# A change to a kernel

A Trainium2 kernel in Tile. Each change is traced through the code before it is run; then its result is given, and at the end why.

## The reference

~~~python
import jax, jax.numpy as jnp
from jax import lax
import numpy as np
D_MODEL = 1024
BATCH = 1
SEQ = 2048
DEPTH = 1
D_MIX = 2 * D_MODEL
D_MLSTM = D_MIX // 2
N_MLSTM_HEADS = 4
DV_HEAD = D_MLSTM // N_MLSTM_HEADS
DQK_HEAD = DV_HEAD // 2
D_QK = N_MLSTM_HEADS * DQK_HEAD
D_CONV = D_MIX - D_MLSTM
N_CONV_GROUPS = 16
CONV_WIDTH = 3
CHUNK = 64
EPS = 1e-6
SPLIT_SIZES = (D_QK, D_QK, D_MLSTM, D_MLSTM, D_MLSTM, N_MLSTM_HEADS, N_MLSTM_HEADS,
               D_CONV, D_CONV, D_CONV, D_CONV)
IN_COLS = 2 * D_QK + 3 * D_MLSTM + 2 * N_MLSTM_HEADS + 4 * D_CONV
kernel_name = "hymba_mlstm_shortconv_hybrid"
def _split_points():
    pts = []
    acc = 0
    for s in SPLIT_SIZES[:-1]:
        acc += s
        pts.append(acc)
    return tuple(pts)
def rms_norm(x, g):
    xf = x.astype(jnp.float32)
    y = xf * lax.rsqrt(jnp.mean(xf * xf, axis=-1, keepdims=True) + EPS)
    return (y * g.astype(jnp.float32)).astype(x.dtype)
def group_rms_norm(x, g, n_groups, out_dtype):
    shp = x.shape
    xf = x.astype(jnp.float32).reshape(shp[:-1] + (n_groups, shp[-1] // n_groups))
    xf = xf * lax.rsqrt(jnp.mean(xf * xf, axis=-1, keepdims=True) + EPS)
    return (xf.reshape(shp) * g.astype(jnp.float32)).astype(out_dtype)
def mlstm_chunkwise(q, k, v, log_i, log_f):
    B_, H_, S_, dk = q.shape
    dv = v.shape[-1]
    nc = S_ // CHUNK
    def to_chunks(t):
        t = t.reshape((B_, H_, nc, CHUNK) + t.shape[3:])
        return jnp.moveaxis(t, 2, 0)
    qc = to_chunks(q.astype(jnp.float32))
    kc = to_chunks(k.astype(jnp.float32))
    vc = to_chunks(v.astype(jnp.float32))
    lic = to_chunks(log_i)
    bc = lax.cumsum(to_chunks(log_f), axis=3)
    causal = jnp.tril(jnp.ones((CHUNK, CHUNK), dtype=bool))
    def step(carry, xs):
        C, n, m = carry
        qx, kx, vx, li, b = xs
        D = b[..., :, None] - b[..., None, :] + li[..., None, :]
        D = jnp.where(causal, D, -jnp.inf)
        inter = b + m[..., None]
        m_comb = jnp.maximum(inter, jnp.max(D, axis=-1))
        Dw = jnp.exp(D - m_comb[..., None])
        inter_w = jnp.exp(inter - m_comb)
        s = jnp.einsum('bhtd,bhsd->bhts', qx, kx) * Dw
        num = (jnp.einsum('bhts,bhsv->bhtv', s, vx)
               + inter_w[..., None] * jnp.einsum('bhtd,bhdv->bhtv', qx, C))
        den = jnp.sum(s, axis=-1) + inter_w * jnp.einsum('bhtd,bhd->bht', qx, n)
        h = num / jnp.maximum(jnp.abs(den), jnp.exp(-m_comb))[..., None]
        bL = b[..., -1]
        a = bL[..., None] - b + li
        m_new = jnp.maximum(bL + m, jnp.max(a, axis=-1))
        decay = jnp.exp(bL + m - m_new)
        w = jnp.exp(a - m_new[..., None])
        kw = kx * w[..., None]
        C_new = decay[..., None, None] * C + jnp.einsum('bhsd,bhsv->bhdv', kw, vx)
        n_new = decay[..., None] * n + jnp.sum(kw, axis=2)
        return (C_new, n_new, m_new), h
    init = (jnp.zeros((B_, H_, dk, dv), jnp.float32),
            jnp.zeros((B_, H_, dk), jnp.float32),
            jnp.zeros((B_, H_), jnp.float32))
    _, hs = lax.scan(step, init, (qc, kc, vc, lic, bc))
    return jnp.moveaxis(hs, 0, 2).reshape(B_, H_, S_, dv)
def causal_depthwise_conv(u, w):
    S_ = u.shape[1]
    up = jnp.pad(u, ((0, 0), (CONV_WIDTH - 1, 0), (0, 0)))
    y = w[0] * up[:, 0:S_]
    for j in range(1, CONV_WIDTH):
        y = y + w[j] * up[:, j:j + S_]
    return y
def hybrid_layer(x, g_pre, g_post, w_in, b_i, b_f, g_head, conv_w, g_conv, w_out):
    B_, S_, _ = x.shape
    h = rms_norm(x, g_pre)
    proj = jnp.einsum('bsd,de->bse', h, w_in)
    q, k, v, o, z_m, i_pre, f_pre, u, gate_b, gate_c, z_c = jnp.split(
        proj, _split_points(), axis=-1)
    def heads(t, dh):
        return t.reshape(B_, S_, N_MLSTM_HEADS, dh).transpose(0, 2, 1, 3)
    qh = heads(q, DQK_HEAD) * (DQK_HEAD ** -0.5)
    kh = heads(k, DQK_HEAD)
    vh = heads(v, DV_HEAD)
    log_i = (i_pre.astype(jnp.float32) + b_i.astype(jnp.float32)).transpose(0, 2, 1)
    log_f = jax.nn.log_sigmoid(
        f_pre.astype(jnp.float32) + b_f.astype(jnp.float32)).transpose(0, 2, 1)
    hm = mlstm_chunkwise(qh, kh, vh, log_i, log_f)
    hm = hm.transpose(0, 2, 1, 3).reshape(B_, S_, D_MLSTM)
    hm = group_rms_norm(hm, g_head, N_MLSTM_HEADS, x.dtype)
    y_m = jax.nn.silu(z_m) * jax.nn.sigmoid(o) * hm
    conv = causal_depthwise_conv(gate_c * u, conv_w)
    y_c = jax.nn.silu(z_c) * group_rms_norm(gate_b * conv, g_conv, N_CONV_GROUPS, x.dtype)
    mix = jnp.concatenate([y_m, y_c], axis=-1)
    out = jnp.einsum('bse,ed->bsd', mix, w_out)
    return x + rms_norm(out, g_post)
def setup_inputs(seed: int = 0) -> dict:
    key = jax.random.key(seed)
    ks = jax.random.split(key, 11)
    x = jax.random.normal(ks[0], (BATCH, SEQ, D_MODEL), jnp.float32)
    norm_pre = 1.0 + 0.02 * jax.random.normal(ks[1], (DEPTH, D_MODEL), jnp.float32)
    norm_post = 1.0 + 0.02 * jax.random.normal(ks[2], (DEPTH, D_MODEL), jnp.float32)
    w_in = jax.random.normal(ks[3], (DEPTH, D_MODEL, IN_COLS), jnp.float32) * (D_MODEL ** -0.5)
    b_igate = 0.1 * jax.random.normal(ks[4], (DEPTH, N_MLSTM_HEADS), jnp.float32)
    b_fgate = (jnp.linspace(3.0, 6.0, N_MLSTM_HEADS, dtype=jnp.float32)[None, :]
               + 0.1 * jax.random.normal(ks[5], (DEPTH, N_MLSTM_HEADS), jnp.float32))
    head_norm = 1.0 + 0.02 * jax.random.normal(ks[6], (DEPTH, D_MLSTM), jnp.float32)
    conv_w = jax.random.normal(ks[7], (DEPTH, CONV_WIDTH, D_CONV), jnp.float32) * (CONV_WIDTH ** -0.5)
    conv_norm = 1.0 + 0.02 * jax.random.normal(ks[8], (DEPTH, D_CONV), jnp.float32)
    w_out = jax.random.normal(ks[9], (DEPTH, D_MIX, D_MODEL), jnp.float32) * (D_MIX ** -0.5)
    return {"x": x, "norm_pre": norm_pre, "norm_post": norm_post, "w_in": w_in,
            "b_igate": b_igate, "b_fgate": b_fgate, "head_norm": head_norm,
            "conv_w": conv_w, "conv_norm": conv_norm, "w_out": w_out}
def reference(x, norm_pre, norm_post, w_in, b_igate, b_fgate, head_norm, conv_w, conv_norm, w_out):
    for l in range(DEPTH):
        x = hybrid_layer(x, norm_pre[l], norm_post[l], w_in[l], b_igate[l], b_fgate[l],
                         head_norm[l], conv_w[l], conv_norm[l], w_out[l])
    return x
_drawn_inputs = setup_inputs
def setup_inputs(seed=0):
    import zlib
    import numpy as np
    out = dict(_drawn_inputs(seed))
    spreads = {}
    factors = {'norm_post': 11.309, 'b_igate': 64.0, 'head_norm': 34.611, 'conv_norm': 21.082}
    for name, (base, spread) in spreads.items():
        noise = np.random.default_rng([zlib.crc32(name.encode()), seed]).standard_normal(out[name].shape)
        drawn = base * np.exp(spread * noise) if base else spread * noise
        out[name] = __import__('jax').numpy.asarray(drawn.astype(out[name].dtype))
    for name, factor in factors.items():
        out[name] = (out[name] * factor).astype(out[name].dtype)
    return out
~~~

## The kernel

This version passes the check below. Parts that the changes do not touch are left out, as marked.

~~~python
from collections import defaultdict
from contextlib import ExitStack
import concourse.bass as bass
import concourse.tile as tile
from concourse import mybir
from concourse.masks import make_identity
from concourse._compat import with_exitstack
F32 = mybir.dt.float32
F32R = mybir.dt.float32r
AF = mybir.ActivationFunctionType
ALU = mybir.AluOpType
PSUM = bass.MemoryType.PSUM
DRAM = bass.MemoryType.DRAM
P = 128
SEQ = 2048
DM = 1024
KT = DM // P
KH = KT // 2
NH = 4
DV = 256
HT = 1024
Q = 512
NC = HT // P
EPS = 1e-6
NEG = -1.0e30
VW = DV + 2
NPAIR = 32
NT = SEQ // P
NOUT = NT // 2
NG = NC // 2
SCALE = float(P) ** -0.5
NPROD = 7
NSTART = 2 * NPROD
PAIRS = (
# ... lines 35 to 38 left out
def pair_columns(kind, i):
    return {
        "qk": (i * P, 512 + i * P),
        "v": (1024 + i * DV, 1024 + i * DV + P),
        "oz": (2048 + i * P, 3072 + i * P),
        "uc": (4104 + i * P, 6152 + i * P),
        "bb": (5128 + 2 * i * P, 5128 + (2 * i + 1) * P),
        "zz": (7176 + 2 * i * P, 7176 + (2 * i + 1) * P),
    }[kind]
# ... lines 48 to 63 left out
):
    nc = tc.nc
    ENGINES = (nc.tensor.engine, nc.vector.engine, nc.scalar.engine, nc.gpsimd.engine, nc.sync.engine)
    traced = {}
    def in_order(start=False):
        ins = nc.cur_bb.bb.instructions
        n = traced.pop("n", 0)
        for i in ins[n:]:
# ... lines 72 to 74 left out
            if prev is not None and not start:
                tc.add_manual_dep(
# ... lines 77 to 81 left out
    const = ctx.enter_context(tc.tile_pool(name="const", bufs=1))
    dram = ctx.enter_context(tc.tile_pool(name="dram", bufs=1, space=DRAM))
    def scratch(name, shape):
        return [dram.tile(shape, F32, name=f"{name}{i}") for i in range(2)]
    y_scr = scratch("y_scr", [NC, 2, P, 4, P])
    h_scr = scratch("h_scr", [NH, NC, 2, P, P])
    g_scr = dram.tile([8, P, HT], F32, name="g_scr")
    graw_scr = scratch("graw_scr", [4, NH, HT])
    r_scr = dram.tile([HT], F32, name="r_scr")
# ... lines 91 to 95 left out
    rstd_scr = dram.tile([NC, P], F32, name="rstd_scr")
    hop_scr = dram.tile([NPROD, P, KH, Q], F32, name="hop_scr")
    w_scr = dram.tile([NPAIR, 4, P, Q], F32, name="w_scr")
    o_scr = scratch("o_scr", [8, P, HT])
    wo_scr = [dram.tile([NPROD, P, KH, Q], F32, name=f"wo_scr{i}") for i in range(2)]
    c_scr = dram.tile([NT, P, DM], F32, name="c_scr")
    eps = const.tile([P, 1], F32, name="eps")
    nc.vector.memset(eps, EPS)
    tiny = const.tile([P, 1], F32, name="tiny")
    nc.scalar.activation(tiny, eps, AF.Sqrt)
    ident = const.tile([P, P], F32, name="ident")
    make_identity(nc, ident)
    cmask = const.tile([P, P], F32, name="cmask")
# ... lines 109 to 113 left out
    zero = const.tile([P, P], F32, name="zero")
    nc.vector.memset(zero, 0.0)
    ones = const.tile([P, P], F32, name="ones")
    nc.vector.memset(ones, 1.0)
    mhalf = const.tile([P, 16], F32, name="mhalf")
    nc.vector.memset(mhalf, -0.5)
    gh = const.tile([P, KT], F32, name="gh")
    gc = const.tile([P, KT], F32, name="gc")
    gp = const.tile([P, KT], F32, name="gp")
    cw = const.tile([P, KT, 3], F32, name="cw")
    gb = const.tile([P, 2], F32, name="gb")
    halo = const.tile([P, KT, 2], F32, name="halo")
    nc.vector.memset(halo, 0.0)
    mcar = const.tile([NH, 1], F32, name="mcar")
    nc.vector.memset(mcar, 0.0)
    state = [const.tile([P, VW], F32, name=f"state{h}") for h in range(NH)]
    vH = const.tile([P, 2, VW], F32R, name="vH")
    vL = const.tile([P, 2, VW], F32R, name="vL")
# ... lines 132 to 135 left out
    rs = const.tile([P, NC], F32, name="rs")
    rs0 = const.tile([P, NC], F32, name="rs0")
    GW = 100
    wgt = const.tile([P, KT, GW], F32R, name="wgt")
    nc.vector.tensor_copy(wgt.rearrange("p k f -> p (k f)"), zero[:, 0:1].broadcast_to([P, KT * GW]))
    cpool = ctx.enter_context(tc.tile_pool(name="cpool", bufs=1, side="right"))
    wp = ctx.enter_context(tc.tile_pool(name="wp", bufs=5, side="right"))
    tpool = ctx.enter_context(tc.tile_pool(name="tpool", bufs=10))
    hpool = ctx.enter_context(tc.tile_pool(name="hpool", bufs=1, side="right"))
    sm = ctx.enter_context(tc.tile_pool(name="sm", bufs=2))
    rawp = ctx.enter_context(tc.tile_pool(name="rawp", bufs=9))
    pps = ctx.enter_context(tc.tile_pool(name="pps", bufs=4, space=PSUM))
    ps = ctx.enter_context(tc.tile_pool(name="ps", bufs=1, space=PSUM))
    def t5(name, dtype=F32):
        return tpool.tile([P, Q], dtype, tag="t5", name=name)
    def c4(tag, name, shape=None, dtype=F32):
        return cpool.tile(shape or [P, HT], dtype, tag=tag, name=name, bufs=2 if tag == "cv" else 1)
    def hop_tile(j, part, name, dtype=F32R):
        return hpool.tile([P, KH, Q], dtype, tag=f"h{j}{part}", name=name)
    def flat(t):
        return t.rearrange("p a b -> p (a b)")
    def split_h(dH, src):
        nc.scalar.copy(dH, src)
    def split_l(dH, dL, src):
        nc.vector.tensor_tensor(dL, src, dH.bitcast(F32), ALU.subtract)
    def split(dH, dL, src):
        split_h(dH, src)
        split_l(dH, dL, src)
    EVAC, WEIGHT, STORE, OTHER = range(4)
# ... lines 165 to 167 left out
    def on(slot, fn, level=OTHER):
        seq[0] += 1
        agenda[max(slot, clock[0])].append((level, seq[0], fn))
    def later(d, fn, level=OTHER):
        on(clock[0] + d, fn, level)
    def store(dst, src, d=1):
        later(d, lambda: nc.sync.dma_start(dst, src), STORE)
    def run_slot():
        while agenda[clock[0]]:
            agenda[clock[0]].sort(key=lambda e: e[:2])
            agenda[clock[0]].pop(0)[2]()
        clock[0] += 1
        in_order()
    hops = {}
# ... lines 182 to 184 left out
    TWO = [(0, 2 + c, j) for c, j in (
# ... lines 186 to 188 left out
    RAW = (0, None, None, 1, None, 3, None)
    SUM = (None, 2, 1, None, 0, None, 3)
    def y_quarter(pas, t, half):
        if pas == 0:
            return y_scr[t // NC][t % NC, half]
        src = o_scr[t // NC]
        return src[4 * half : 4 * half + 4, :, t % NC * P : (t % NC + 1) * P].rearrange("e p t -> p e t")
    def load_raw(key, src):
        t = rawp.tile([P, Q], F32, tag="raw", name="wraw")
        nc.sync.dma_start(t if len(src.shape) == 2 else t.rearrange("p (e t) -> p e t", t=P), src)
        wraw[key] = t
    def kept(hf, n):
        return hf == 1 and n > 1
    def sub(out_, a, b):
        nc.vector.tensor_tensor(out_, a, b, ALU.subtract)
    def w_load(i):
        hf, n, j = wseq[i]
        if kept(hf, n):
            load_raw((hf, n, j), wt[n, RAW[j]] if SUM[j] is None else w_scr[n, SUM[j]])
            return
        for q in ((0,), (2,), (3,), (1,), (), (), ())[j]:
            load_raw((hf, n, q), wt[n, q] if hf < 2 else y_quarter(hf - 2, 2 * n + q // 2, q % 2))
    def w_sum(i):
        hf, n, j = key = wseq[i]
# ... lines 213 to 215 left out
        A = {q: wraw.get((hf, n, q)) for q in range(4)}
# ... lines 217 to 219 left out
        if j == 1:
            t = rawp.tile([P, Q], F32, tag="raw", name="s3")
# ... lines 222 to 236 left out
    def w_high(i):
        W = wp.tile([P, 2, KH, P], F32R, tag="w", name="w")
        split_h(flat(W[:, 0]), wsrc[wseq[i]])
        wops[wseq[i]] = (W[:, 0], W[:, 1])
    def w_low(i):
        wH, wL = wops[wseq[i]]
        split_l(flat(wH), flat(wL), wsrc.pop(wseq[i]))
    def plan_weights():
        for i in range(len(wseq)):
            s = NSTART + i
            for d, fn in ((8, w_load), (3, w_low), (4, w_high), (5, w_sum)):
                on(s - d, lambda i=i, fn=fn: fn(i), WEIGHT)
    def mm_prod(bank, W, B, start, stop):
        (wH, wL), (bH, bL) = W, B
        for k in range(KH):
            first = start and k == 0
            kw = {} if start else {"skip_group_check": True}
            nc.tensor.matmul(bank, wH[:, k, :], bH[:, k, :], start=first, stop=False, **kw)
            nc.tensor.matmul(bank, wH[:, k, :], bL[:, k, :], start=False, stop=False, **kw)
            nc.tensor.matmul(bank, wL[:, k, :], bH[:, k, :], start=False, stop=stop and k == KH - 1, **kw)
    S = {}
    def seg(qd):
        return slice(Q * qd, Q * qd + Q)
    def in_sbuf(src, psum):
        if not psum:
            return src
        t = t5("cs")
        nc.scalar.copy(t, src)
        return t
    def turned(t, dst):
        def go():
            tr = t5("tr")
            nc.vector.transpose(tr, t)
            tr3 = tr.rearrange("p (c q) -> p c q", q=32)
            for i in range(4):
                store(dst[i], tr3[32 * i : 32 * i + 32])
        later(1, go)
    def take_qk(hf, h, ch, qd, src, psum):
        t = in_sbuf(src, psum)
        store(qk_scr[ch][hf][h][:, seg(qd)], t)
        if ch == 1:
            turned(t, kt_scr[hf][h][seg(qd)].rearrange("(c a) (i q) -> i a c q", a=32, q=32))
    def take_v(hf, h, ch, qd, src, psum):
        t = in_sbuf(src, psum)
        turned(t, v_scr[hf][h][seg(qd), ch * P : (ch + 1) * P].rearrange("(c a) (i q) -> i a c q", a=32, q=32))
    def sigmoid(src):
        dst = t5("sg")
        nc.scalar.activation(dst, src, AF.Sigmoid)
        return dst
    def take_oz(hf, e, ch, qd, src, psum):
        if ch == 0:
            S["so", qd] = sigmoid(src)
        else:
            def go():
                S["z", qd] = (src, sigmoid(src))
            later(1, go)
            if hf == 0:
                later(3, lambda: gate_oz(hf, e, qd))
            else:
                later(1, lambda: readout_load(e, qd))
                later(4, lambda: gate_oz(hf, e, qd))
    def readout_load(e, qd):
        t = S["h", qd] = t5("yh")
        h, dv = divmod(e, 2)
        nc.sync.dma_start(
            t.rearrange("p (c t) -> p c t", t=P),
            h_scr[1][h, 4 * qd : 4 * qd + 4, dv].rearrange("c p t -> p c t"))
    def gate_oz(hf, e, qd):
        so = S.pop(("so", qd))
        z, sz = S.pop(("z", qd))
        nc.vector.scalar_tensor_tensor(z, z, gh[:, e : e + 1], so, ALU.mult, ALU.mult)
        nc.vector.tensor_tensor(z, z, sz, ALU.mult)
        if hf:
            nc.vector.tensor_tensor(z, z, S.pop(("h", qd)), ALU.mult)
        store((g_scr, o_scr[1])[hf][e][:, seg(qd)], z)
    def take_uc(hf, j, ch, qd, src, psum):
# ... lines 313 to 316 left out
        elif qd == 0:
            a = S.pop(("uc", 0))
            cu = S["cu"] = c4("cu", "cu", [P, HT + 2])
            def go():
                nc.vector.tensor_copy(cu[:, 0:2], halo[:, j, :])
                nc.vector.tensor_tensor(cu[:, 2 : Q + 2], a, src, ALU.mult)
            later(1, go)
        else:
            cu = S["cu"]
            nc.vector.tensor_tensor(cu[:, Q + 2 : HT + 2], src, S.pop(("uc", 1)), ALU.mult)
            later(1, lambda: conv_0(j, cu))
    def conv_0(j, cu):
        cv = c4("cv", "cv")
        S["cv", j % 2] = cv
        nc.scalar.activation(cv, cu[:, 0:HT], AF.Copy, scale=cw[:, j, 0:1])
        nc.vector.tensor_copy(halo[:, j, :], cu[:, HT : HT + 2])
        for tap in (1, 2):
            later(tap, lambda tap=tap: nc.vector.scalar_tensor_tensor(
                cv, cu[:, tap : HT + tap], cw[:, j, tap : tap + 1], cv, ALU.mult, ALU.add))
    def take_bb(hf, g, ch, qd, src, psum):
        cv = S["cv", ch]
        if (ch, qd) == (0, 0):
            S["red"] = sm.tile([P, HT // 32], F32, tag="red", name="red", bufs=1)
        def mult():
            nc.vector.tensor_tensor(cv[:, seg(qd)], src, cv[:, seg(qd)], ALU.mult)
            later(1, square)
        def square():
            sq = t5("sq")
            nc.scalar.activation(sq, cv[:, seg(qd)], AF.Square)
            other = S.pop(("sq", qd), None)
            if other is None:
                S["sq", qd] = sq
            else:
                later(1, lambda: group_stat(g, qd, sq, other))
        if psum:
            mult()
        else:
            later(1, mult)
    def group_stat(g, qd, sq, other):
        red = S["red"][:, 16 * qd : 16 * qd + 16]
        nc.vector.tensor_tensor(sq, sq, other, ALU.add)
        nc.vector.transpose(other, sq)
        nc.vector.tensor_reduce(
            red, other.rearrange("p (j b) -> p j b", b=32), mybir.AxisListType.X, ALU.add)
        rstd(red, 1.0 / 64.0)
        later(3, lambda: group_norm(g, qd, red))
    def rstd(t, scale):
        nc.gpsimd.tensor_scalar(t, t, scale, EPS, ALU.mult, ALU.add)
        nc.gpsimd.tensor_tensor(t, t, mhalf[:, 0 : t.shape[-1]], ALU.pow)
    def group_norm(g, qd, red):
        bc = t5("bc")
        nc.vector.transpose(bc, red[:, :, None].broadcast_to([P, Q // 32, 32]))
        for ch in range(2):
            cv = S["cv", ch][:, seg(qd)]
            j = 2 * g + ch
            nc.vector.scalar_tensor_tensor(cv, cv, gc[:, j : j + 1], bc, ALU.mult, ALU.mult)
    def take_zz(hf, g, ch, qd, src, psum):
        def silu():
            sg = sigmoid(src)
            later(1, lambda: gate_zz(hf, g, ch, qd, src, sg))
        if psum:
            silu()
        else:
            later(1, silu)
    def gate_zz(hf, g, ch, qd, src, sg):
        cv = S["cv", ch][:, seg(qd)]
        nc.vector.tensor_tensor(sg, src, sg, ALU.mult)
        nc.vector.tensor_tensor(sg, sg, cv, ALU.mult)
        half, e = divmod(2 * g + ch, 4)
        store(
            y_scr[hf][4 * qd : 4 * qd + 4, half, :, e, :].rearrange("c p t -> p c t"),
            sg.rearrange("p (c t) -> p c t", t=P))
    TAKE = {"qk": take_qk, "v": take_v, "oz": take_oz, "uc": take_uc, "bb": take_bb, "zz": take_zz}
    def part_store(n, ch, qd, src, psum):
        store(c_scr[2 * n + ch][:, seg(qd)], in_sbuf(src, psum))
    def part_load(n, ch, qd):
        S["pc", ch, qd] = t5("pc")
        nc.sync.dma_start(S["pc", ch, qd], c_scr[2 * n + ch][:, seg(qd)])
    def row_take(n, ch, qd, src, psum):
        t = 2 * n + ch
        end = n == NOUT - 1
        o = S["ot", t, qd] = op.tile([P, Q], F32, tag="ot", name="ot", bufs=4)
        nc.vector.tensor_tensor(o, src, S.pop(("pc", ch, qd)), ALU.add)
        full = ("oss", t) in S
        if not full:
            S["oss", t] = op.tile([P, 2], F32, tag="oss", name="oss", bufs=4)
        ss = S["oss", t][:, qd : qd + 1]
        if full != end:
            S["xr", t] = op.tile([P, DM], F32, tag="xr", name="xr")
            nc.sync.dma_start(S["xr", t], x[t * P : (t + 1) * P, :])
        def square():
            nc.scalar.activation(t5("junk"), o, AF.Square, accum_out=ss)
        def scale():
            nc.vector.tensor_tensor(o, o, S["gpost"][:, seg(qd)], ALU.mult)
        if not end:
            later(1, square)
            later(2, scale)
            if full:
                later(1, lambda: row_rstd(t))
                later(3, lambda: row_out(t))
            return
        square()
        if full:
            row_rstd(t)
        scale()
        if (ch, qd) == (0, 1):
            row_out(t + 1)
            row_out(t)
    def row_rstd(t):
        a, b = (S["oss", t][:, qd : qd + 1] for qd in range(2))
        nc.gpsimd.tensor_tensor(a, a, b, ALU.add)
        rstd(a, 1.0 / DM)
    def row_out(t):
        xr, r = S.pop(("xr", t)), S.pop(("oss", t))[:, 0:1]
        for qd in (1, 0):
            o, dst = S.pop(("ot", t, qd)), out[t * P : (t + 1) * P, seg(qd)]
            nc.vector.scalar_tensor_tensor(o, o, r, xr[:, seg(qd)], ALU.mult, ALU.add)
            store(dst, o, 0 if t >= NT - 2 else 1)
    TAKE_OUT = (part_store, row_take)
    def bank_(name):
        return pps.tile([P, Q], F32, tag="pp", name=name)
    def products(hf, n, d_bank):
        bank = {}
        sb = {}
        def take(ch, qd, src, psum=False):
            if hf > 1:
                TAKE_OUT[hf - 2](n, ch, qd, src, psum)
            else:
                kind, i = PAIRS[n]
                TAKE[kind](hf, i, ch, qd, src, psum)
        def evac(j):
            if j == 0:
                bank["Y"] = bank_("uY")
                nc.scalar.copy(bank["Y"], bank["X"])
            elif j == 1:
                sb["p"] = t5("p")
                nc.scalar.copy(sb["p"], bank["D"])
            elif j == 2:
                sb["u"] = t5("u2")
                nc.scalar.copy(sb["u"], bank["Y"])
            elif j == 3:
                take(0, 0, bank["X"], True)
            elif j == 4:
                c = t5("c22")
                nc.vector.tensor_tensor(c, sb["p"], bank["Y"], ALU.add)
                take(1, 1, c)
            elif j == 5:
                c = t5("c21")
                nc.vector.tensor_tensor(c, sb["u"], bank["D"], ALU.add)
                take(1, 0, c)
            else:
                take(0, 1, bank["Y"], True)
        def step(j):
            if j < 2:
                bank["XD"[j]] = (bank_, d_bank)[j]("u" + "XD"[j])
            mm_prod(bank["XDYXYDY"[j]], wops.pop((hf, n, j)), hops[hf, j], j < 2, True)
            later(1, lambda: evac(j), EVAC)
            run_slot()
        return step
    def pair(hf, n):
        step = products(hf, n, bank_)
        for j in range(NPROD):
            step(j)
    def two_pairs():
        steps = {n: products(0, n, lambda name: ps.tile([P, Q], F32, tag="n", name=name, bufs=2)) for n in (2, 3)}
        for _, n, j in TWO:
            steps[n](j)
    def gate_weights():
        raw = S.pop("wg")
        for w in range(2):
            nc.scalar.copy(wgt[:, :, 64 * w : 64 * w + 4], raw[:, :, 4 * w : 4 * w + 4])
            nc.vector.tensor_tensor(
                wgt[:, :, 64 * w + 32 : 64 * w + 36], raw[:, :, 4 * w : 4 * w + 4],
                wgt[:, :, 64 * w : 64 * w + 4].bitcast(F32), ALU.subtract)
    def gate_proj(terms):
        bank = ps.tile([P, Q], F32, tag="n", name="gate", bufs=2)[:GW]
        todo = [(B, lo, k, o) for B, lo in terms for k in range(KH) for o in range(2)]
        for i, (B, lo, k, o) in enumerate(todo):
            nc.tensor.matmul(
                bank, wgt[:, lo * KH + k, :], B[o][:, k, :], start=i == 0, stop=i == len(todo) - 1)
        return bank
    def gate_take(hf, qd, bank):
        t = t5("graw")[0:GW]
        nc.scalar.copy(t, bank)
        for i in range(4):
            store(graw_scr[hf][i][:, seg(qd)], t[32 * i : 32 * i + NH])
    def plan_gates(hf, s, scaled):
        W32 = HT * NH // P
        wide = lambda a: a.rearrange("h (c q) -> (h c) q", q=W32)
        f, li, e, d, s2, pz = (
            sm.tile([P, W32], F32, tag="g" + n, name="g" + n, bufs=1) for n in ("f", "li", "e", "d", "s2", "p"))
        R = {}
        def load():
            R["raw"] = sm.tile([P, 4, W32], F32, tag="graw", name="graww", bufs=1)
            for i in range(4):
                nc.sync.dma_start(R["raw"][:, i], wide(graw_scr[hf][i]))
            if scaled:
                R["r"] = sm.tile([P, W32], F32, tag="gr", name="gr", bufs=1)
                for h in range(NH):
                    nc.sync.dma_start(R["r"][h * W32 : (h + 1) * W32], r_scr.rearrange("(c q) -> c q", q=W32))
        def combine():
            for w, t in enumerate((li, f)):
                hi, lo = R["raw"][:, 2 * w], R["raw"][:, 2 * w + 1]
                if scaled:
                    nc.vector.tensor_tensor(t, hi, lo, ALU.add)
                    nc.vector.tensor_tensor(t, t, R["r"], ALU.mult)
                    nc.vector.tensor_scalar(t, t, gb[:, w : w + 1], None, ALU.add)
                else:
                    nc.vector.scalar_tensor_tensor(t, hi, gb[:, w : w + 1], lo, ALU.add, ALU.add)
            store(wide(gate_scr[hf][0]), li)
        def decay():
            nc.scalar.activation(e, f, AF.Abs)
            nc.scalar.activation(e, e, AF.Exp, scale=-1.0)
        def log1p_0():
            nc.vector.tensor_scalar(d, e, 2.0, None, ALU.add)
            nc.vector.reciprocal(d, d)
            nc.vector.tensor_tensor(e, e, d, ALU.mult)
            nc.vector.tensor_tensor(s2, e, e, ALU.mult)
            nc.vector.tensor_scalar(pz, s2, 2.0 / 17.0, 2.0 / 15.0, ALU.mult, ALU.add)
        def log1p_1(cs):
            for c in cs:
                nc.vector.tensor_tensor(pz, pz, s2, ALU.mult)
                nc.vector.tensor_scalar(pz, pz, 2.0 / c, None, ALU.add)
        def log1p_2():
            log1p_1((5, 3, 1))
            nc.vector.tensor_tensor(pz, pz, e, ALU.mult)
            nc.vector.scalar_tensor_tensor(f, f, 0.0, pz, ALU.min, ALU.subtract)
            store(wide(gate_scr[hf][1]), f)
        def rows_load():
            for w, key in enumerate(("li", "lf")):
                R[key] = c4("cv", key, [NH, HT])
                nc.sync.dma_start(R[key], gate_scr[hf][w])
        def rows_0():
            R["b"] = c4("rb", "brow", [NH, HT])
            R["m"] = c4("cu", "mrow", [NH, HT])
            for c in range(NC // 2):
                scan(c)
        def scan(c):
            sl = slice(c * P, (c + 1) * P)
            nc.vector.tensor_tensor_scan(R["b"][:, sl], R["lf"][:, sl], zero[:NH, :], 0.0, ALU.add, ALU.add)
        def rows_1():
            for c in range(NC // 2, NC):
                scan(c)
        def rows_2():
            nc.vector.tensor_tensor_scan(R["m"], R["lf"], R["li"], mcar[:, 0:1], ALU.add, ALU.max)
        def rows_3():
            sub(R["li"], R["li"], R["b"])
            sub(R["b"], R["b"], R["m"])
            store(row_scr[hf][0], R["b"])
        def rows_4():
            b, m, iw = R["b"], R["m"], R["lf"]
            nc.vector.tensor_scalar(iw[:, 0:P], b[:, 0:P], mcar[:, 0:1], None, ALU.add)
            m3 = m.rearrange("p (c t) -> p c t", t=P)
            nc.vector.tensor_tensor(
                iw.rearrange("p (c t) -> p c t", t=P)[:, 1:, :],
                b.rearrange("p (c t) -> p c t", t=P)[:, 1:, :],
                m3[:, : NC - 1, P - 1 : P].broadcast_to([NH, NC - 1, P]),
                ALU.add,
            )
            nc.vector.tensor_copy(mcar, m[:, HT - 1 : HT])
        def rows_5():
            iw, m = R["lf"], R["m"]
            nc.scalar.activation(iw, iw, AF.Exp)
            store(row_scr[hf][1], iw)
            nc.scalar.activation(m, m, AF.Exp, scale=-1.0)
        def cols():
            pt = ps.tile([P, 2, NC, NH], F32, tag="g", name="gcol")
            for i, t in enumerate((R["li"], R["m"])):
                for c in range(NC):
                    nc.tensor.transpose(pt[:, i, c, :], t[:, c * P : (c + 1) * P], ident[:NH, :NH])
            R["pt"] = pt
        def cols_take():
            col = sm.tile([P, 2, NC, NH], F32, tag="col", name="col", bufs=2)
            nc.vector.tensor_copy(col, R["pt"])
            S["col", hf] = col
# ... lines 592 to 597 left out
    def mm3(out_, lhs, rhs, start, stop):
        (aH, aL), (bH, bL) = lhs, rhs
        nc.tensor.matmul(out_, aH, bH, start=start, stop=False)
        nc.tensor.matmul(out_, aH, bL, start=False, stop=False)
        nc.tensor.matmul(out_, aL, bH, start=False, stop=stop)
    def plan_group(hf, h, g, s):
        st = {}
        ts = slice(2 * P * g, 2 * P * g + 2 * P)
        C = state[h]
        def load():
            st["qk"] = ml.tile([P, 2, 2, P], F32, tag="qk", name="qk")
            for i in range(2):
                nc.sync.dma_start(flat(st["qk"][:, i]), qk_scr[i][hf][h][:, ts])
            st["kT"] = ml.tile([P, 2, P], F32, tag="kT", name="kT")
            nc.sync.dma_start(st["kT"], kt_scr[hf][h][ts].rearrange("(c p) d -> p c d", p=P))
            st["v"] = ml.tile([P, 2, DV], F32, tag="v", name="vraw")
            nc.sync.dma_start(st["v"], v_scr[hf][h][ts].rearrange("(c p) d -> p c d", p=P))
            for i, key in enumerate(("R", "iw")):
                st[key] = ml.tile([P, 2, P], F32, tag=key, name=key, bufs=1 + i)
                nc.sync.dma_start(flat(st[key]), row_scr[hf][i, h : h + 1, ts].broadcast_to([P, 2 * P]))
        def weights_0():
            split_h(vH[:, :, :DV], st["v"])
            for c in range(2):
                nc.vector.scalar_tensor_tensor(
                    st["R"][:, c, :], st["R"][:, c, :], S["col", hf][:, 0, 2 * g + c, h : h + 1], cmask,
                    ALU.add, ALU.add)
        def weights_1():
            split_l(vH[:, :, :DV], vL[:, :, :DV], st["v"])
            nc.scalar.activation(st["R"], st["R"], AF.Exp)
            st["ss"] = sm.tile([P, 2], F32, tag="hss", name="hss")
        def scores():
            q, k = st["qk"][:, 0], st["qk"][:, 1]
            pt = st["sT"] = ps.tile([P, 2, P], F32, tag="s", name="sT")
            for c in range(2):
                nc.tensor.matmul(pt[:, c, :], k[:, c, :], q[:, c, :], start=True, stop=True)
            st["tk"], st["tp"] = st["kT"], st["R"]
            st["tq"] = q
            nc.vector.tensor_tensor(
                st["kT"], st["kT"], st["R"][:, :, P - 1 : P].broadcast_to([P, 2, P]), ALU.mult)
        def weigh():
            nc.vector.scalar_tensor_tensor(st["R"], st["sT"], SCALE, st["R"], ALU.mult, ALU.mult)
            nc.vector.scalar_tensor_tensor(st["tq"], st["tq"], SCALE, st["iw"], ALU.mult, ALU.mult)
            high("k")
        def high(key):
            H = ml.tile([P, 2, P], F32R, tag=key + "H", name=key + "H")
            L = ml.tile([P, 2, P], F32R, tag=key + "L", name=key + "L")
            st[key] = (H, L)
            split_h(H, st["t" + key])
        def low(key):
            split_l(*st[key], st["t" + key])
        def lows():
            high("p")
            high("q")
            low("k")
        def more_lows():
            low("p")
            low("q")
        def state_high():
            cH = ml.tile([P, VW], F32R, tag="cH", name="cH")
            cL = ml.tile([P, VW], F32R, tag="cL", name="cL")
            S["C", h] = (cH, cL)
            split_h(cH, C)
        def state_low():
            split_l(*S["C", h], C)
        def chunk(c):
            vc = (vH[:, c, :], vL[:, c, :])
            of = lambda key: tuple(t[:, c, :] for t in st[key])
            pn = st["n", c] = ps.tile([P, VW], F32, tag="n", name="num", bufs=2)
            mm3(pn, of("p"), vc, True, first(c))
            if not first(c):
                mm3(pn, of("q"), S["C", h], False, True)
            if not last(c):
                pu = st["u", c] = ps.tile([P, VW], F32, tag="n", name="upd", bufs=2)
                mm3(pu, of("k"), vc, True, True)
        def first(c):
            return (hf, g, c) == (0, 0, 0)
        def last(c):
            return (hf, g, c) == (1, NG - 1, 1)
        def update(c):
            if first(c):
                nc.vector.tensor_copy(C, st["u", c])
            elif not last(c):
                nc.vector.scalar_tensor_tensor(
                    C, C, st["iw"][:, c, P - 1 : P], st["u", c], ALU.mult, ALU.add)
            rd = st["rd", c] = sm.tile([P, 1], F32, tag="rd", name="rd")
            den = st["n", c][:, DV : DV + 1]
            nc.vector.tensor_scalar(rd, den, S["col", hf][:, 1, 2 * g + c, h : h + 1], None, ALU.max)
            nc.vector.scalar_tensor_tensor(rd, den, -1.0, rd, ALU.mult, ALU.max)
            nc.vector.reciprocal(rd, rd)
        def readout(c):
            if not last(c):
                state_high()
            nb = st["num", c] = ml.tile([P, DV], F32, tag="num", name="numsb", bufs=2)
            nc.scalar.activation(nb, st["n", c][:, :DV], AF.Copy, scale=st["rd", c])
            nc.scalar.activation(st["n", c][:, :DV], nb, AF.Square, accum_out=st["ss"][:, c : c + 1])
        def norm():
            for c in range(2):
                nb = st["num", c]
                nc.scalar.activation(nb, nb, AF.Copy, scale=st["ss"][:, c : c + 1])
        def out_():
            hT = ml.tile([P, 2, 8, 32], F32, tag="hT", name="hT")
            for c in range(2):
                nc.vector.transpose(flat(hT[:, c]), st["num", c])
            dst = h_scr[hf][h, 2 * g : 2 * g + 2].rearrange("c e (j a) (i q) -> i a (c e j) q", a=32, q=32)
            for i in range(4):
                store(dst[i], hT[32 * i : 32 * i + 32].rearrange("a c j q -> a (c j) q"))
        todo = [
            (-5, load), (-2, weights_0), (-1, weights_1), (0, scores), (1, weigh), (2, lows),
            (3, more_lows), (4, lambda: chunk(0)), (5, lambda: update(0)), (6, lambda: readout(0)),
            (7, state_low), (8, lambda: chunk(1)), (9, lambda: update(1)), (10, lambda: readout(1)),
            (11, lambda: rstd(st["ss"], 1.0 / DV)), (13, norm), (14, out_),
        ]
# ... lines 710 to 715 left out
    def norm_stat(i):
        xn = c4("rb", "xn")
        nc.sync.dma_start(xn, x[HT + i * P : HT + (i + 1) * P, :])
        later(3, lambda: nc.scalar.activation(xn, xn, AF.Square, accum_out=rs[:, i : i + 1]))
    def norm_fin():
        rstd(rs, 1.0 / DM)
        def turn():
            pt = ps.tile([NC, P], F32, tag="g", name="rsT")
            nc.tensor.transpose(pt, rs, ident)
            def go():
                rr = sm.tile([NC, P], F32, tag="rsrow", name="rsrow", bufs=1)
                nc.vector.tensor_copy(rr, pt)
                store(rstd_scr, rr)
            later(1, go)
        later(2, turn)
    def norm_bc():
        S["rb"] = c4("rb", "rstdbc")
        nc.sync.dma_start(S["rb"], rstd_scr.rearrange("c t -> (c t)")[None].broadcast_to([P, HT]))
    def hop_load(k):
        S["b", k] = []
        for half in range(2):
            t = c4("cv", "hb")
            nc.sync.dma_start(t, xt[half * KH + k, :, HT:])
            S["b", k].append(t)
    def hop_make(k):
        b1, b2 = S.pop(("b", k))
        B0, B1, B2, B3 = b1[:, seg(0)], b1[:, seg(1)], b2[:, seg(0)], b2[:, seg(1)]
        T = {}
        def put(j, t):
            store(hop_scr[j][:, k, :], t)
        def norm(half, t):
            kk = half * KH + k
            nc.vector.scalar_tensor_tensor(t, t, gp[:, kk : kk + 1], S["rb"], ALU.mult, ALU.mult)
        def first():
            norm(0, b1)
            put(0, B0)
        def second():
            norm(1, b2)
            put(3, B2)
            put(6, B3)
        def third():
            tt = c4("cu", "hT12", [P, 2, Q])
            T[1], T[2] = tt[:, 0], tt[:, 1]
            sub(T[1], B1, B0)
            sub(T[2], B3, T[1])
            put(4, T[1])
            put(2, T[2])
        def fourth():
            T[3], T[4] = t5("hT3"), t5("hT4")
            sub(T[3], B3, B1)
            sub(T[4], B2, T[2])
            put(1, T[3])
            put(5, T[4])
        for d, fn in enumerate((first, second, third, fourth)):
            later(d, fn)
    STAGE = ("cv", "cv", "cu", "rb")
    def hop_source(pas, j):
        if pas == 1:
            return hop_scr[j]
        half, ch = {0: (0, 0), 3: (1, 0), 6: (1, 1)}.get(j, (None, None))
        if half is None:
            return wo_scr[pas - 2][j]
        r = WOUT0[pas - 2] + half * KH * P
        return wout[r : r + KH * P, seg(ch)].rearrange("(e p) c -> p e c", p=P)
    def hop_fill(pas, m):
# ... lines 781 to 787 left out
        else:
            parts = [(ks, S["stage"].tile([P, 2, Q], F32, tag=f"st{i}", name="hst"))]
# ... lines 790 to 792 left out
    def hop_high(pas, m):
        j, parts = S["fill", pas, m]
        if m % 2 == 0:
            hops[pas, j] = (hop_tile(j, "H", f"hH{j}"), hop_tile(j, "L", f"hL{j}"))
        for ks, t in parts:
            split_h(hops[pas, j][0][:, ks], t)
    def hop_low(pas, m):
        j, parts = S.pop(("fill", pas, m))
        H, L = hops[pas, j]
        for ks, t in parts:
            split_l(H[:, ks], L[:, ks], t)
    def start():
# ... lines 805 to 811 left out
        U = {b: (hop_tile(j, "H", f"uH{b}"), hop_tile(j, "L", f"uL{b}"))
             for b, j in ((0, 3), (2, 6), (1, 2), (3, 4))}
        def raw(b, k, n=1):
            if b < 2:
                return (r0, r1)[b][:, k : k + n]
            if b == 2:
                return r2[k // 2][:, k % 2 : k % 2 + n]
            return r3[:, k : k + n] if k < 2 else r3t[k - 2][:, None, :]
        def load(b, k):
            nc.sync.dma_start(raw(b, k)[:, 0], xt[(b // 2) * KH + k, :, seg(b % 2)])
        def col(b, k):
            kk = (b // 2) * KH + k
            return gp[:, kk : kk + 1]
        def u_high(b, k):
            nc.scalar.activation(U[b][0][:, k], raw(b, k)[:, 0], AF.Copy, scale=col(b, k))
        def u_low(b, k):
            H, L = U[b][0][:, k], U[b][1][:, k]
            nc.vector.scalar_tensor_tensor(
                L, raw(b, k)[:, 0], col(b, k), H.bitcast(F32), ALU.mult, ALU.subtract)
        xt_, ssq, dg = {}, {}, {}
        def rows_load(i):
            if i % 2 == 0:
                xt_[i // 2] = hop_tile(i // 4, "HL"[i // 2 % 2], "xrows", F32)
            nc.sync.dma_start(flat(xt_[i // 2])[:, i % 2 * DM : i % 2 * DM + DM], x[i * P : (i + 1) * P, :])
        def squares(i):
            t = flat(xt_[i // 2])[:, i % 2 * DM : i % 2 * DM + DM]
            nc.scalar.activation(t, t, AF.Square, accum_out=rs0[:, i : i + 1])
        def inverse(qd):
            rstd(rs0[:, 4 * qd : 4 * qd + 4], 1.0 / DM)
        def diagonal(qd):
            dg[qd] = t5("dg")
            for i in range(4):
                c = 4 * qd + i
                nc.scalar.activation(
                    dg[qd][:, i * P : (i + 1) * P], ident, AF.Copy, scale=rs0[:, c : c + 1])
        def spread(qd):
            ssq[qd] = ps.tile([P, Q], F32, tag="g", name="ssq")
            nc.tensor.matmul(ssq[qd], ones, dg[qd], start=True, stop=True)
        def spread_take(qd):
            nc.scalar.copy(rb[:, seg(qd)], ssq[qd])
        def norm(b):
            for k in range(KH):
                t = raw(b, k)[:, 0]
                nc.vector.scalar_tensor_tensor(t, t, col(b, k), rb[:, seg(b % 2)], ALU.mult, ALU.mult)
        def parts(*bs):
            return ((0, 2), (2, 1), (3, 1)) if 3 in bs else ((0, 2), (2, 2))
        def diff(o, a, b):
            for k, n in parts(o, a, b):
                sub(raw(o, k, n), raw(a, k, n), raw(b, k, n))
        def fill(j, b, which=slice(None)):
            if (0, j) not in hops:
                hops[0, j] = hop_tile(j, "H", f"hH{j}"), hop_tile(j, "L", f"hL{j}")
            H, L = hops[0, j]
            for k, n in parts(b)[which]:
                split(H[:, k : k + n], L[:, k : k + n], raw(b, k, n))
        A = {}
        def weights(n, q):
            if n == 0 and q < 3:
                W = wp.tile([P, 2, KH, P], F32R, tag="w", name="w")
            else:
                W = startw.tile([P, 2, KH, P], F32R, tag=f"w{n}{q}", name="w")
            split(flat(W[:, 0]), flat(W[:, 1]), wraw.pop((0, n, q)))
            A[n, q] = (W[:, 0], W[:, 1])
        def plain_k(bank, n, ch, qd, half, k):
            (wH, wL), (bH, bL) = A[n, 2 * ch + half], U[2 * half + qd]
            first, end = (half, k) == (0, 0), (half, k) == (1, KH - 1)
            nc.tensor.matmul(bank, wH[:, k, :], bH[:, k, :], start=first, stop=False)
            nc.tensor.matmul(bank, wH[:, k, :], bL[:, k, :], start=False, stop=False)
            nc.tensor.matmul(bank, wL[:, k, :], bH[:, k, :], start=False, stop=end)
        def plain(n, ch, qd):
            bank = bank_("u")
            for half in range(2):
                for k in range(KH):
                    plain_k(bank, n, ch, qd, half, k)
            return bank
        def plain_copy(bank):
            t = t5("u")
            nc.scalar.copy(t, bank)
            return t
        def plain_take(n, ch, qd, bank, t=None):
            t = t or t5("u")
            nc.vector.tensor_tensor(t, bank, rb[:, seg(qd)], ALU.mult)
            kind, i = PAIRS[n]
            slot = {("v", 0, 0): 16, ("v", 0, 1): 19, ("v", 1, 0): 21, ("v", 1, 1): 23, ("qk", 1, 1): 15}
            later(slot.get((kind, ch, qd), clock[0]) - clock[0], lambda: TAKE[kind](0, i, ch, qd, t, False))
# ... lines 897 to 910 left out
        S["wg"] = sm.tile([P, KT, 8], F32, tag="wgraw", name="wgraw", bufs=1)
# ... lines 912 to 921 left out
        warm = ps.tile([P, 2, P], F32, tag="s", name="warm")
        for _ in range(16):
            nc.tensor.matmul(warm[:, 0, :], ones, zero, start=True, stop=True)
        banks = [bank_("u") for _ in range(2)]
# ... lines 926 to 955 left out
        gate = gate_proj(((U[0], 0), (U[2], 1)))
# ... lines 957 to 987 left out
        run_slot()
        gate = gate_proj(((U[1], 0), (U[3], 1)))
        diff(1, 3, 1)
        run_slot()
# ... lines 992 to 995 left out
        on(clock[0], lambda: fill(1, 1))
        on(clock[0], lambda: gate_take(0, 1, gate))
        run_slot()
        on(clock[0], lambda: diff(1, 3, 0))
        run_slot()
        on(NSTART + 2, lambda: diff(2, 2, 1))
        for i, (j, b, at) in enumerate(((2, 1, 0), (4, 0, 3), (5, 2, 5), (6, 3, 7))):
            on(NSTART + at, lambda j=j, b=b: fill(j, b, slice(0, 1)))
            on(NSTART + at + 1, lambda j=j, b=b: fill(j, b, slice(1, None)))
        assert clock[0] == NSTART
    WOUT0 = (HT, 0)
    def wo_make(p, k):
        R = {}
        def load():
            R["a"], R["b"] = c4("cv", "woa"), c4("cv", "wob")
            for half, key in enumerate("ab"):
                r = WOUT0[p] + (half * KH + k) * P
                nc.sync.dma_start(R[key], wout[r : r + P, :])
        def put(j, t):
            store(wo_scr[p][j][:, k, :], t)
        def first():
            B0, B1, B3 = R["a"][:, seg(0)], R["a"][:, seg(1)], R["b"][:, seg(1)]
            R["t"] = c4("cu", "woT12", [P, 2, Q])
            T1, T2 = R["t"][:, 0], R["t"][:, 1]
            sub(T1, B1, B0)
            sub(T2, B3, T1)
            put(4, T1)
            put(2, T2)
        def second():
            B1, B2, B3 = R["a"][:, seg(1)], R["b"][:, seg(0)], R["b"][:, seg(1)]
            t = c4("rb", "woT34", [P, 2, Q])
            sub(t[:, 0], B3, B1)
            sub(t[:, 1], B2, R["t"][:, 1])
            put(1, t[:, 0])
            put(5, t[:, 1])
        return (0, load), (4, first), (6, second)
    def o_make(t, half):
        es, ts = slice(4 * half, 4 * half + 4), slice(t * P, (t + 1) * P)
        R = {}
        view = lambda a: a.rearrange("p (e t) -> p e t", t=P)
        def load():
            R["h"], R["g"] = t5("yh"), t5("yg")
            for i in range(2):
                nc.sync.dma_start(
                    view(R["h"])[:, 2 * i : 2 * i + 2, :], h_scr[0][2 * half + i, t].rearrange("e p t -> p e t"))
            nc.sync.dma_start(view(R["g"]), g_scr[es, :, ts].rearrange("e p t -> p e t"))
        def mult():
            nc.vector.tensor_tensor(R["h"], R["h"], R["g"], ALU.mult)
            store(o_scr[0][es, :, ts].rearrange("e p t -> p e t"), view(R["h"]))
        return (0, load), (3, mult)
    U = NPAIR * NPROD
    OZ0 = 24 * NPROD
    in_order(True)
    plan_weights()
    sw = ExitStack()
    startw = sw.enter_context(tc.tile_pool(name="startw", bufs=1))
# ... lines 1052 to 1054 left out
    ml = mlx.enter_context(tc.tile_pool(name="ml", bufs=1, reuse_waits="tile"))
    plan_gates(0, 18, True)
    plan_gates(1, U + 9, False)
    for hf, first in enumerate((47, U + 36)):
        s = first - 10
        for i in range(NH * NG):
            s += 10
# ... lines 1062 to 1067 left out
    on(OZ0 + 4, norm_bc)
    for k in range(KH):
        on(OZ0 + 10 + 9 * k, lambda k=k: hop_load(k))
        on(OZ0 + 15 + 9 * k, lambda k=k: hop_make(k))
        for p, s in enumerate((U + OZ0, 2 * U)):
            for d, fn in wo_make(p, k):
                on(s + 10 + 9 * k + d, fn)
# ... lines 1075 to 1077 left out
    def plan_fill(pas, end):
        for m in range(2 * NPROD):
            s = end - 6 + 11 * m // 14
            n = 4 if pas == 1 else 9
            if m == 13 and pas > 1:
                early = end + 1
            elif m >= n:
                early = end - 6 + 11 * (m - n) // 14 + 2
            elif m < 4:
                early = end - 11 + m // 2
            else:
                early = end - 7 + (m - 4) // 2
            def load(m=m):
                S["fill", pas, m] = hop_fill(pas, m)
            on(early, load)
            on(s, lambda m=m: hop_high(pas, m))
            on(s + 1, lambda m=m: hop_low(pas, m))
    OUT = NOUT * NPROD
    for pas, end in ((1, U), (2, 2 * U), (3, 2 * U + OUT)):
        plan_fill(pas, end)
    two_pairs()
    for n in range(4, NPAIR):
        pair(0, n)
    for n in range(NPAIR):
        if n == NPAIR - 1:
            mlx.close()
            stx = ExitStack()
            S["stage"] = stx.enter_context(tc.tile_pool(name="stage", bufs=1, reuse_waits="tile"))
        pair(1, n)
        if n == 0:
            for qd, terms in enumerate((((0, 0), (3, 1)), ((0, 0), (4, 0), (6, 1)))):
                bank = gate_proj([(hops[1, j], lo) for j, lo in terms])
                later(0, lambda qd=qd, bank=bank: gate_take(1, qd, bank))
    for n in range(NOUT):
        s = 2 * U + OUT + n * NPROD
        for d, ch, qd in ((1, 0, 0), (2, 1, 1), (3, 1, 0), (4, 0, 1)):
            on(s + d, lambda n=n, ch=ch, qd=qd: part_load(n, ch, qd))
    for n in range(NOUT):
        pair(2, n)
    step = products(3, 0, bank_)
    for j in range(NPROD):
        if j == 4:
            stx.close()
            op = ctx.enter_context(tc.tile_pool(name="op", bufs=2, reuse_waits="tile"))
            S["gpost"] = op.tile([P, DM], F32, tag="gpost", name="gpost", bufs=1)
            nc.sync.dma_start(S["gpost"], g_post.broadcast_to([P, DM]))
        step(j)
    for n in range(1, NOUT):
        pair(3, n)
    while any(agenda.values()):
        run_slot()
def kernel(**inputs):
    import numpy as np
    import concourse.bacc as _bacc
# ... lines 1132 to 1135 left out
    def pair_up(a):
        rest = a.shape[1:]
        a = a.reshape(4, 4, 2, 32, *rest)
        return a.swapaxes(1, 2).reshape(1024, *rest)
# ... lines 1140 to 1143 left out
    def quarters(kind, i):
        return np.stack([
            w[k * KH * P : (k + 1) * KH * P, c : c + P].reshape(KH, P, P).transpose(1, 0, 2).reshape(P, KH * P)
            for c in pair_columns(kind, i) for k in range(2)
        ])
# ... lines 1149 to 1162 left out
    }
    nc = _bacc.Bacc("TRN2", target_bir_lowering=False, num_devices=1, dynamic_dma_scratch_size=1024)
    arrays, args = {}, []
    for name, a in host.items():
        a = np.ascontiguousarray(a)
        arrays[f"in_{name}_dram"] = a
        args.append(nc.dram_tensor(f"in_{name}_dram", a.shape, _mybir.dt.from_np(a.dtype), kind="ExternalInput").ap())
    args.append(nc.dram_tensor("out_0_dram", (SEQ, DM), F32, kind="ExternalOutput").ap())
# ... lines 1171 to 1175 left out
~~~

## The check

Each version is built for the chip and then run in the instruction-level simulator with its race detector on. The run must end, and the outputs must be finite and agree with the reference within bounds. A version can fail by a data race, a semaphore race, a deadlock, NaN or inf, wrong values, a read of memory that it has not written, or a refusal by the build. The simulator fills memory that was never written with NaN and refuses most reads of bytes that still belong to an earlier tile. Tile gives a tile its slot at its first write; tiles of one tag take their slots in the order in which the code first writes them, while other ready work may be reordered; a deadlock over slots is found when the kernel is built.

## Change 1, to the kernel above

~~~diff
--- before.py
+++ after.py
@@ -495,6 +495,20 @@
             nc.tensor.matmul(
                 bank, wgt[:, lo * KH + k, :], B[o][:, k, :], start=i == 0, stop=i == len(todo) - 1)
         return bank
+    def gate_pair(B0, B2, T1, B3):
+        banks = [ps.tile([P, Q], F32, tag="n", name="gate", bufs=2)[:GW] for _ in range(2)]
+        def terms(bank, todo, first, kw):
+            todo = [(B, lo, k, o) for B, lo in todo for k in range(KH) for o in range(2)]
+            for i, (B, lo, k, o) in enumerate(todo):
+                nc.tensor.matmul(
+                    bank, wgt[:, lo * KH + k, :], B[o][:, k, :], start=first and i == 0,
+                    stop=i == len(todo) - 1, **kw)
+        more = {"skip_group_check": True}
+        terms(banks[0], [(B0, 0)], True, {})
+        nc.scalar.copy(banks[1], banks[0])
+        terms(banks[0], [(B2, 1)], False, more)
+        terms(banks[1], [(T1, 0), (B3, 1)], False, more)
+        return banks
     def gate_take(hf, qd, bank):
         t = t5("graw")[0:GW]
         nc.scalar.copy(t, bank)
@@ -1105,9 +1119,9 @@
             S["stage"] = stx.enter_context(tc.tile_pool(name="stage", bufs=1, reuse_waits="tile"))
         pair(1, n)
         if n == 0:
-            for qd, terms in enumerate((((0, 0), (3, 1)), ((0, 0), (4, 0), (6, 1)))):
-                bank = gate_proj([(hops[1, j], lo) for j, lo in terms])
-                later(0, lambda qd=qd, bank=bank: gate_take(1, qd, bank))
+            banks = gate_pair(*(hops[1, j] for j in (0, 3, 4, 6)))
+            for qd in range(2):
+                later(0, lambda qd=qd: gate_take(1, qd, banks[qd]))
     for n in range(NOUT):
         s = 2 * U + OUT + n * NPROD
         for d, ch, qd in ((1, 0, 0), (2, 1, 1), (3, 1, 0), (4, 0, 1)):
~~~

### Trace

1. Hunks.
 - Hunk 1 adds `gate_pair(B0, B2, T1, B3)`. It takes two PSUM tiles of tag "n" (pool `ps`, `bufs=2`, [128, 512] fp32, sliced to 100 partitions), one ScalarE copy from PSUM to PSUM, and three matmul runs, two of them with no `start`.
 - Hunk 2 replaces two calls of `gate_proj` with one `gate_pair` on hops 0, 3, 4, 6 of pass 1, then two `gate_take(1, qd, banks[qd])`. No pool, tag or shape changes.

2. Is the algebra the same? Before, qd 0 was (hop 0, weight half 0) + (hop 3, half 1), and qd 1 was (0,0) + (4,0) + (6,1). In `hop_make`, `put(0, B0)`, `put(3, B2)`, `put(6, B3)`, `put(4, T1)` and `sub(T1, B1, B0)` give B0 + T1 = B1. The new order of arguments is (0, 3, 4, 6) = B0, B2, T1, B3. Bank 0 gets B0·w0 + B2·w1. Bank 1 gets a seed B0·w0, then T1·w0 + B3·w1. As arithmetic the two agree, provided the seed survives and is added to.

3. Matmul counts. `terms(banks[0], [(B0, 0)], True, {})` makes 4 k × 2 o = 8 matmuls; only i = 0 carries `start=True`, and i = 7 carries stop. The next run is 8 matmuls on bank 0 with `start=first and i == 0`, which is False throughout. The third run is 16 matmuls on bank 1, again all start=False. So no start matmul ever touches bank 1 in this group.

4. Bank 0 first. Its i = 0 matmul clears the written-bits of the whole 2 KiB bank on the quadrants written (100 partitions round up to 128) and sets them on all 512 columns. The copy reads the bank in between and changes no bit. The second run finds 512 set columns and adds. Does stop hurt? The Trainium skill's PSUM page says last_mm has no observable effect, and `more` turns off the group check. Bank 0 ends right.

5. Bank 1: `nc.scalar.copy(banks[1], banks[0])` is its only earlier write. The same page states that ScalarE writes neither set nor clear the written-bits, and that a matmul without first_mm adds where the bit is set and overwrites where it is clear. So the question is what bits the earlier tenant of that slot left, over columns 0 to 511.

6. Who had tag "n" last? The clock at the call: `assert clock[0] == NSTART` gives 14; `two_pairs()` runs 14 steps if `TWO` covers both pairs, then n = 4..31 gives 28 × 7 = 196; so 14 + 14 + 196 = 224 = U = 32 × 7, as the schedule expects. `pair(1, 0)` adds 7, so the call comes at slot 231.
 - `two_pairs` uses full-width [P, Q] tiles of "n" in slots 14 to 27.
 - Groups of hf 0 start at `first` = 47: s = 47, 57, ..., 197 for NH·NG = 16 groups (lines 1062 to 1067 are left out and may shift some). `chunk(0)` is at s + 4 and `chunk(1)` at s + 8, so about 51 up to 205.
 - Groups of hf 1 start at U + 36 = 260, after slot 231.
 So the last tenants before the call are the `num` and `upd` tiles of hf 0's groups.

7. Widths of those tenants. `pn = ... ps.tile([P, VW], F32, tag="n", name="num", bufs=2)` and `pu` likewise, with VW = 256 + 2 = 258. `mm3(pn, of("p"), vc, True, first(c))` starts with start=True: it clears the bits of the whole 2 KiB bank on four quadrants, and then sets columns 0 to 257 only. The q product adds to the same 258 columns. `mm3(pu, of("k"), vc, True, True)` does the same in its bank. `last(c)` is true only for hf 1, so each chunk of hf 0 takes both a num and an upd.

8. Does it depend on which of the two slots bank 1 gets? First trip, (0,0,0): num and upd, one slot each. Middle trip: num, upd again. Last trip, chunk(1) of (h, g) = (3, 3): num, upd. With two slots and dozens of narrow tiles since slot 27, both slots last held a 258-column tile begun by a start matmul. Whichever slot bank 1 takes, bits are set on columns 0..257 and clear on 258..511.

9. Running the third run by hand. i = 0: B = T1, lo = 0, k = 0, o = 0. Columns 0..257: bit set, seed + product, as wanted. Columns 258..511: bit clear, the product overwrites the seed, and the bit is set. i = 1..15 then add everywhere. Final bank 1: columns 0..257 = B1·w0 + B3·w1; columns 258..511 = (B1 − B0)·w0 + B3·w1. The B0·w0 term is lost on 254 tokens.

10. Is there a passing analogue that would contradict this? `evac(0)` does `nc.scalar.copy(bank["Y"], bank["X"])` and then start=False products. Those banks are tag "pp", whose printed tiles are all [P, Q], with 512-column matmuls: X and `plain` set every column. There the bits are set; the difference is the narrow tenants of tag "n".

11. Does the lost term reach the output? `gate_take(1, 1, bank)` copies 512 columns to `graw_scr[1]`, and its four row blocks (32·i) are the input and forget gates' high and low parts. `plan_gates(1, ...)` combines them. The missing part is a half-length projection of normalised activations, of order 0.7 in standard deviation. `log_i` goes into exp, so the weights of 254 positions change by factors of about two, and the cumulative forget gate changes as well. The head norm rescales whole rows and cannot undo relative weights among keys. `head_norm` is scaled by 34.6, so that branch is not negligible.

12. Finite or not? The overwritten columns hold finite matmul results; the copy wrote 100 × 512 finite values. Wgt rows that are unused were zeroed. Nothing makes NaN; the running maximum still stabilises the exps.

13. Remaining places. ScalarE may read and write PSUM in fp32, and the two tiles are two banks. The copy waits for run 1, run 2 waits for the copy's read of bank 0, and run 3 waits for its write of bank 1, through Tile's tracking. Slots: two tiles of "n" were taken before too; both are released by `gate_take`, and the next num comes after 260, so no cycle is seen. Hops 0, 3, 4, 6 were already used in `pair(1, 0)` and by the old call. `in_order` is partly left out, but program order on each engine agrees with the data flow.

14. Weighing: no fault of build, order or space appears. The seed in bank 1 is lost on columns 258 to 511 on every schedule, because the bits there were cleared by a narrow start matmul. The forecast is finite but wrong values.

Verdict before the run: it gives wrong values (chance of passing: 4 in 100).

### Result

The version gave wrong values.

~~~text
output 0 (1, 2048, 1024): relative error 1.286e-01 (under 2e-2 is asked for); farthest at (0, 1997, 396): 17.725364685058594 for -9.44158935546875
~~~

## Trying a fix

Step 9 found it: the seed in `banks[1]` is overwritten on columns 258 to 511. Output 0's error 1.286e-01 exceeds 2e-2; its farthest token, 1997 = 1024 + 512 + 461, lies there. The repair here sets all 512 columns' bits before the copy.

~~~diff
--- before.py
+++ after.py
@@ -506,4 +506,5 @@
         more = {"skip_group_check": True}
         terms(banks[0], [(B0, 0)], True, {})
+        nc.tensor.matmul(banks[1], wgt[:, 0, :], B0[0][:, 0, :], start=True, stop=True)
         nc.scalar.copy(banks[1], banks[0])
         terms(banks[0], [(B2, 1)], False, more)
~~~

The added matmul covers 100 partitions and 512 columns of `banks[1]`, so every bit the third run meets is set. The copy then replaces its data by the seed and leaves the bits alone, and 16 products add to it. The slot is now first written by TensorE, still after `banks[0]`, and the copy waits for that write. No tile is added. A left-out ordering helper or a group check remains a small risk. Chance of passing: 93 in 100.

The patched version passed the check.

The run confirms that setting the bits of `banks[1]` before the copy is enough; the patched version was not run on a chip. The patch cures the fault and keeps the shared B0·w0 product and both copied banks. It gives up one matmul: 33 instead of the change's 32, against 40 with two `gate_proj` calls. The other printed PSUM seed, `nc.scalar.copy(bank["Y"], bank["X"])`, needs no mending by the printed tiles.

## Why change 1 failed

The deciding rule is the Trainium skill's PSUM page: a ScalarE write changes no written-bit, and a matmul without `first_mm` adds only where the bit is set. A chip would be harmed too, since the page gives the rule as measured on trn2. Before the change, each `gate_proj` group began with `start=i == 0` and seeded nothing from ScalarE, so the bits left by the narrow tiles did not matter.

The trace in hindsight. Steps 5 to 9 decided it, and they hold: bits follow the last start matmul, and the last tenants cover 258 of 512 columns. The recount holds: U = 224, the call at slot 231, and 254 columns lost. Step 6 took the group starts from `first` = 47 and U + 36 with part of that loop left out, but the bank reuse does not hang on the exact slots. Step 10's contrast was tested against printed "pp" tiles only; `start` is partly left out. Step 11's sizes were estimates; the failing result settles that the loss is large enough. The place of the farthest error fits the lost columns but is no proof alone, since the scan carries errors forward. The finite error settles step 12, and the run reaching a comparison settles step 13's doubt over slots. The patched version, which differs in one start matmul on `banks[1]`, bears out the cause.

To carry over. When a ScalarE or VectorE write seeds a PSUM bank for matmuls without start, find the last start matmul or 1- or 2-byte PE transpose (which clears the bits too and sets none) in that physical bank on each 32-partition quadrant concerned, and check that the matmul writes from it on set every column the new group adds to. After a narrower tile begun by a start matmul, the seed is overwritten on the remaining columns; only a seed of zero is safe either way.
